# A change to a kernel

A Trainium2 kernel in raw Bass. Each change is traced through the code before it is run; then its result is given, and at the end why.

## The inputs

From the reference program:

~~~python
D_MODEL = 1024
BATCH = 1
SEQ = 2048
DEPTH = 2
CHUNK = 64
EPS = 1e-6
NEG_INF = -1e30
S5_WIDTH = D_MODEL // 2
S5_GROUP = 16
S5_GROUPS = S5_WIDTH // S5_GROUP
S5_STATE = 64
S5_DT_MIN = 1e-3
S5_DT_MAX = 1e-1
SWA_HEAD_DIM = 64
SWA_HEADS = (D_MODEL // 2) // SWA_HEAD_DIM
SWA_KV_HEADS = 2
SWA_GROUP = SWA_HEADS // SWA_KV_HEADS
SWA_WIDTH = SWA_HEADS * SWA_HEAD_DIM
SWA_KV_WIDTH = SWA_KV_HEADS * SWA_HEAD_DIM
SWA_WINDOW = 128
WIN_CHUNKS = SWA_WINDOW // CHUNK
KEY_BLOCK = WIN_CHUNKS * CHUNK
T5_BUCKETS = 32
T5_MAX_DIST = SWA_WINDOW
EVEN_IN = 2 * S5_WIDTH + 2 * SWA_WIDTH + 2 * SWA_KV_WIDTH
EVEN_MIX = S5_WIDTH + SWA_WIDTH
GLA_HEADS = 4
GLA_DK = D_MODEL // 8
GLA_DV = D_MODEL // 4
GLA_K_WIDTH = GLA_HEADS * GLA_DK
GLA_V_WIDTH = GLA_HEADS * GLA_DV
GLA_GATE_RANK = 16
GLA_TAU = 16.0
ODD_IN = 2 * GLA_K_WIDTH + 2 * GLA_V_WIDTH + GLA_GATE_RANK
ODD_MIX = GLA_V_WIDTH
N_EVEN = (DEPTH + 1) // 2
N_ODD = DEPTH // 2
~~~

The reference program's inputs, by name, type and shape:

~~~text
x: float32 [1, 2048, 1024]
norm_w: float32 [2, 1024]
final_norm: float32 [1024]
rel_bias_table: float32 [32, 8]
ev_w_in: float32 [1, 1024, 2304]
ev_w_out: float32 [1, 1024, 1024]
s5_lam_re: float32 [1, 32, 64]
s5_lam_im: float32 [1, 32, 64]
s5_log_dt: float32 [1, 32]
s5_b_re: float32 [1, 32, 64, 16]
s5_b_im: float32 [1, 32, 64, 16]
s5_c_re: float32 [1, 32, 16, 64]
s5_c_im: float32 [1, 32, 16, 64]
s5_d: float32 [1, 512]
s5_w_glu: float32 [1, 512, 512]
s5_b_glu: float32 [1, 512]
swa_sinks: float32 [1, 8]
od_w_in: float32 [1, 1024, 3088]
od_w_out: float32 [1, 1024, 1024]
gla_w_a2: float32 [1, 16, 512]
gla_b_a: float32 [1, 512]
gla_norm: float32 [1, 1024]
~~~

## The kernel

This version passes the check below. Parts that the changes do not touch are left out, as marked.

~~~python
import math
from contextlib import ExitStack
import numpy as np
import concourse.bass as bass
from concourse import mybir
F32 = mybir.dt.float32
F32R = mybir.dt.float32r
ALU = mybir.AluOpType
ACT = mybir.ActivationFunctionType
AX_X = mybir.AxisListType.X
ds = bass.ds
LN_EXP = "natural_log_exp_and_others"
EXP_TANH = "exp_and_others"
P = 128
SEQ = 2048
# ... lines 16 to 22 left out
GRP = 16
NGRP = S5_W // GRP
ST = 64
TS = P // GRP
NC = SEQ // TS
# ... lines 28 to 63 left out
class Chain:
    def __init__(self, eng, sem):
        self.eng, self.sem, self.base, self.n, self.i, self.per = eng, sem, 0, 0, None, 0
    def value(self, k):
        return self.base + k if self.i is None else self.base + self.i * self.per + k
    def link(self, op):
        self.n += 1
        op.then_inc(self.sem, 1)
        self.eng.wait_ge(self.sem, self.value(self.n))
# ... lines 73 to 76 left out
        self.base, self.n, self.i, self.per = self.base + self.n, 0, i, per
# ... lines 78 to 81 left out
    def leave(self, count):
        self.base, self.n, self.i = self.base + count * self.per, 0, None
class Core:
# ... lines 85 to 98 left out
    def sems(self, name, n):
        return [self.sem(f"{name}{i}") for i in range(n)]
class Gate:
    def __init__(self, nc, c, base, ht_hi_at, ht_lo_at):
        at = lambda name, off, shape, dt=F32: nc.alloc_sbuf_tensor_at("glu_" + name, shape, dt, offset=base + int(off * 1024))
# ... lines 104 to 110 left out
        self.g_in, self.ga_in, self.att_in = c.sems("glu_g_in", 3), c.sems("glu_ga_in", NB), c.sems("glu_att_in", NB)
# ... lines 112 to 116 left out
cols = lambda b: slice(b * BLK, (b + 1) * BLK)
by_step = lambda ap: ap.rearrange("p (c s) -> p s c", s=TS)
in_steps = lambda ap: ap.rearrange("p (s c) -> p s c", s=TS)
# ... lines 120 to 132 left out
def by_state(a):
# ... lines 134 to 136 left out
    dt = np.broadcast_to(a["s5_log_dt"], (ST, NGRP))
    dt = np.concatenate([twice(dt), pairs(dt)], axis=1)
    skip = np.zeros((P, 48), np.float32)
    skip[0:GRP, 0:NGRP] = a["s5_d"].reshape(NGRP, GRP).T
# ... lines 141 to 151 left out
def even_layer(nc, prm, scr, ht_hi, ht_lo, cst, base, glu):
# ... lines 153 to 162 left out
    NQ = NGRP // 2
    TB = 16
    S_IN, S_OUT = (lambda s: 40 + 3 * s), (lambda s: 43 + 3 * s)
    A0 = 38
    LOAD_W = {8 * (g - 1) - 2 * (g in (9, 17)): g for g in range(3, N_GRP)}
    SPLIT_W = {8 * (g - 1) + 4 - 4 * (g in (9, 17)): g for g in range(3, N_GRP)}
    NCH = SEQ // CHUNK
# ... lines 170 to 175 stand in the diff
        if g == G_K:
            return scr["k_pad"][:, CHUNK + b * BLK:CHUNK + (b + 1) * BLK]
        if g == G_V:
            return scr["v_pad"][:, CHUNK + b * BLK:CHUNK + (b + 1) * BLK]
        if g < G_GA:
# ... lines 181 to 183 left out
    with ExitStack() as ctx:
        c = Core(nc, ctx, "ev_")
        K1 = 1024
        at = lambda name, off, shape, dt=F32: nc.alloc_sbuf_tensor_at("ev_" + name, shape, dt, offset=base + int(off * K1))
# ... lines 188 to 198 left out
        A = 28
        tab = at("s5_tables", A, [P, 2, 3 * P])
        cs = at("s5_cos_sin", A + 3, [P, 2, 2, NC])
        ut = at("s5_u", A + 7, [P, 2, NC])
        v_sw, v_rot = at("s5_v_swapped", A + 10, [P, NC]), at("s5_v_turned", A + 11, [P, NC])
        z, z_sw = at("s5_z", A + 12, [P, NC]), at("s5_z_swapped", A + 13, [P, NC])
        pz = at("s5_pz", A + 14, [P, NC + 1])
        e = at("s5_gelu", A + 15.25, [P, NC])
        go = at("s5_out", A + 16.25, [P, 2, NC])
# ... lines 208 to 215 stand in the diff
        bx0, bx1 = at("s5_bbar0", B + 6.25, [P, NGRP, GRP]), at("s5_bbar1", B + 8.25, [P, NGRP, GRP])
        sc_all = at("s5_of_group", B + 10.25, [P, 16, 48])
        sc = {n: sc_all[:, k] for k, n in enumerate(("dt", "lre", "lim", "d", "a", "th", "k", "r", "cos", "sin", "t1", "t2",
                                                     "wr", "wi"))}
        prod = at("s5_products", B + 13.25, [P, 4, 128])
# ... lines 221 to 234 stand in the diff
        vk = at("at_v_by_key", B + 8.5, [P, 2, P])
        bias = at("at_bias", B + 9.5, [P, 4, KEYS])
        s = at("at_scores", B + 11.5, [P, 2, 4, KEYS])
        pt = at("at_probs_turned", B + 15.5, [P, 4, P])
        o = at("at_out", B + 17.5, [P, 2, 4, 2 * CHUNK])
        th = at("gate_tanh", B + 21.5, [P, BLK])
        small = at("at_small", B + 23.5, [P, 13, 4])
# ... lines 242 to 244 left out
        table, oneh, dvec = (at("at_table", 46.75, [BUCKETS, HEADS]), at("at_onehot", A + 16.25, [BUCKETS, NREL]),
                             at("at_by_distance", A + 17.25, [HEADS, NREL]))
# ... lines 247 to 251 left out
        ps_vin = bank[0][:, 0:NC]
        ps_y = bank[0][:, NC:2 * NC]
        ps_bt = bank[2][:, 0:2 * P].rearrange("p (k t) -> p k t", k=2)
        ps_k = bank[3][0:GRP, 0:2 * P].rearrange("p (k t) -> p k t", k=2)
# ... lines 256 to 259 left out
        x_in, w_in, u_stored, stored = c.sems("x_in", XB), c.sem("w_in"), c.sems("u_stored", 2), c.sems("stored", 4)
        (made, nrow_in, ssq_done, var_done, rstd_done, xn_done, turned, hi_done, lo_done, w_hi_done, w_ready, acc_full,
         acc_free, th_done) = (c.sem(n) for n in (
            "made", "nrow_in", "ssq_done", "var_done", "rstd_done", "xn_done", "turned", "hi_done", "lo_done", "w_hi_done",
            "w_ready", "acc_full", "acc_free", "th_done"))
        (chain, pchain, prm_in, bc_in, exp_dt, a_ready, exp_r, th_ready, trig, y_ready,
         bx_ready, zero_in, bp_ready, b_turned, bm_ready, bst, cp_ready, k_done, ker_copied, ker_ready, cqst,
         cs_made) = (c.sem("s5_" + n) for n in (
# ... lines 268 to 274 stand in the diff
            "v_done", "v_swapped", "z_ready", "z_swapped", "pz_ready", "y_done", "squared", "arg_ready", "tanh_done", "g_ready"))
        g_st = c.sems("s5_g_st", 2)
        (set_in, dist_in, dist_ready, dist_sb, dist_out, bias_in, achain, s_done, m_ready, e_done, r_ready, p_ready, p_turned,
         pt_ready, v_turned, v_ready, o_done, o_read) = (c.sem("at_" + n) for n in (
            "set_in", "dist_in", "dist_ready", "dist_sb", "dist_out", "bias_in", "chain", "s_done", "m_ready", "e_done",
            "r_ready", "p_ready", "p_turned", "pt_ready", "v_turned", "v_ready", "o_done", "o_read"))
        at_in, o_st = c.sems("at_in", 2), c.sems("at_o_st", 2)
# ... lines 282 to 288 stand in the diff
                def load_x(t):
                    if t >= XB:
                        sp.wait_ge(turned, 2 * (t - XB) + 2)
                    sp.dma_start(xt[:, t % XB], prm["x"][t * P:(t + 1) * P, :]).then_inc(x_in[t % XB], 16)
# ... lines 293 to 296 left out
                def store_acc(n):
                    g, b = accs[n]
                    if g < G_K:
                        sp.wait_ge(acc_free, n + 1)
                        if b % 2 == 1:
                            h = half_of(g, b)
                            sp.dma_start(u_steps[g * P:(g + 1) * P, :, (b - 1) * GLU_C:(b + 1) * GLU_C],
                                         ustage[:, h].rearrange("p (s c) -> p s c", s=TS)).then_inc(u_stored[h], 16)
                    else:
                        sp.wait_ge(acc_free, n + 1)
                        sp.dma_start(target(g, b), stage[:, n % 4]).then_inc(stored[n % 4], 16)
                def store_bm(q):
                    dst = scr["tab"][2 * q:2 * q + 2].rearrange("g p c -> p g c")
                    sp.wait_ge(bm_ready, q + 1)
# ... lines 311 to 318 stand in the diff
                        sp.dma_start(scr["toep"][2 * q + j][:, :, AHEAD:STRIDE],
                                     ker[:, 2 * (q % 2) + j].unsqueeze(1).broadcast_to([GRP, TS, P])).then_inc(toep_st[q % 2], 16)
# ... lines 321 to 333 stand in the diff
                    sp.wait_ge(cqst, 16 * (i // 2 + 1))
                    q = i // 2
                    sp.wait_ge(toep_st[q % 2], 32 * (q // 2 + 1))
                    sp.wait_ge(zero_in, 16)
                    sp.dma_start(tab[:, j, 0:2 * P], scr["tab"][i]).then_inc(ld[j], 16)
                    shifted = scr["toep"][i].rearrange("i k c -> i (k c)")[:, AHEAD:AHEAD + TS * (STRIDE - GRP)]
                    sp.dma_start(tab[:, j, 2 * P:3 * P], shifted.rearrange("i (k c) -> k i c", k=TS)[:, :, 0:P]).then_inc(ld[j], 16)
                    sp.dma_start(cs[:, j].rearrange("p k c -> p (k c)"),
                                 scr["cs"][i].rearrange("st k c -> st (k c)").unsqueeze(0).broadcast_to([2, ST, 2 * NC])
                                 ).then_inc(ld[j], 16)
                    sp.dma_start(ut[:, j], u_steps[i * GRP:(i + 1) * GRP].rearrange("i s c -> s i c")).then_inc(ld[j], 16)
                def store_g(i):
                    sp.wait_ge(g_ready, i + 1)
                    sp.dma_start(g_steps[i * GRP:(i + 1) * GRP].rearrange("i s c -> s i c"), go[:, i % 2]
                                 ).then_inc(g_st[i % 2], 16)
                def store_zeros():
                    sp.wait_ge(zero_made, 1)
                    sp.dma_start(scr["toep"].rearrange("g i k c -> (g i k) c").rearrange("(p m) c -> p m c", p=P)[:, :, 0:AHEAD],
                                 zeros[:, 0:AHEAD].unsqueeze(1).broadcast_to([P, NGRP, AHEAD])).then_inc(zero_in, 16)
# ... lines 353 to 358 left out
                def set_attention():
                    sp.wait_ge(bst, TAB_ALL)
                    sp.wait_ge(cqst, TAB_ALL)
                    for k in range(2):
                        sp.wait_ge(toep_st[k], TOEP_ALL)
                    with nc.allow_non_contiguous_dma(reason="small parameters"):
                        sk = prm["swa_sinks"].rearrange("o (kv pair jp) -> o jp kv pair", kv=2, jp=2)
                        for jp in range(2):
                            for kv in range(2):
                                sp.dma_start(sink[jp * CHUNK:(jp + 1) * CHUNK, 2 * kv:2 * kv + 2],
                                             sk[0:1, jp, kv, :].broadcast_to([CHUNK, 2])).then_inc(set_in, 16)
                def spread_distances():
                    sp.wait_ge(dist_sb, 1)
                    sp.dma_start(scr["dist"].rearrange("(h q m) -> h q m", h=HEADS, q=CHUNK),
                                 dvec[:].unsqueeze(1).broadcast_to([HEADS, CHUNK, NREL])).then_inc(dist_out, 16)
# ... lines 374 to 413 left out
                def load_g(b):
                    for k in range(2):
                        sp.wait_ge(g_st[k], 16 * (NGRP // 2))
# ... lines 417 to 420 left out
                sp.dma_start(cst["ident"][:], prm["ident"]).then_inc(ident_in, 16)
                load_w(0)
                sp.dma_start(nrow[:], prm["norm_w"][0].rearrange("(o d) -> o d", o=1).broadcast_to([P, D])).then_inc(nrow_in, 16)
# ... lines 424 to 436 left out
                for p in range(12, p_end):
# ... lines 438 to 459 left out
                    if p == TB + 2 * NQ + 5:
# ... lines 461 to 463 left out
                    if p == TB + 5:
                        spread_distances()
                    if p == TB + 2 * NQ + 13:
# ... lines 467 to 489 left out
                for k in range(2):
                    sp.wait_ge(g_st[k], 16 * (NGRP // 2))
                    sp.wait_ge(o_st[k], 16 * (NT // 2))
            @block.gpsimd
            def _(pool):
# ... lines 495 to 499 left out
                def inverse(t):
                    pool.wait_ge(ssq_done, t + 1)
                    g.tensor_tensor(var[:, t:t + 1], ssq[:, t:t + 1], eps, ALU.add).then_inc(var_done, 1)
                    pool.wait_ge(var_done, t + 1)
                    g.tensor_tensor(rstd[:, t:t + 1], var[:, t:t + 1], half, ALU.pow).then_inc(rstd_done, 1)
                def cmul(out, a, b, n):
# ... lines 506 to 509 left out
                    ch.link(g.tensor_tensor(t[3], a[1], b[0], ALU.mult))
                    ch.mark(g.tensor_tensor(out[0], t[0], t[1], ALU.subtract))
                    ch.link(g.tensor_tensor(out[1], t[2], t[3], ALU.add))
                def powers(tr, ti, count):
                    one = lambda t, n: t[:, :, n:n + 1]
                    n = 1
                    while n < count:
                        w = (one(tr, n).broadcast_to([P, 16, n]), one(ti, n).broadcast_to([P, 16, n]))
                        cmul((tr[:, :, n + 1:2 * n + 1], ti[:, :, n + 1:2 * n + 1]), (tr[:, :, 1:n + 1], ti[:, :, 1:n + 1]), w, n)
                        n *= 2
                        yield
                def turns():
                    pair = lambda n: sc_all[:, n, 32:48].unsqueeze(2)
                    names = ("dt", "lre", "lim", "d", "a", "th", "k", "r", "cos", "sin", "t1", "t2", "wr", "wi")
# ... lines 524 to 526 left out
                    a, b = (col("cos"), col("sin")), (col("t1"), col("t2"))
                    for step in range(3):
                        dst = (one(fine_r, 1), one(fine_i, 1)) if step == 2 else b
                        cmul(dst, a, a, 1)
                        a, b = b, a
                        yield
                    for tr, ti in ((fine_r, fine_i), (crs_r, crs_i)):
                        ch.mark(g.memset(tr[:, :, 0], 1.0))
                        ch.link(g.memset(ti[:, :, 0], 0.0))
                    yield from powers(fine_r, fine_i, 16)
                    cm = lambda o_, i_: g.tensor_tensor(o_, i_, one(fine_r, 0), ALU.mult)
                    ch.mark(cm(one(crs_r, 1), one(fine_r, 16)))
                    ch.link(cm(one(crs_i, 1), one(fine_i, 16)))
                    yield
                    yield from powers(crs_r, crs_i, 8)
                    cmul((crs_r[:, :, 9:16], crs_i[:, :, 9:16]), (crs_r[:, :, 1:8], crs_i[:, :, 1:8]),
                         (one(crs_r, 8).broadcast_to([P, 16, 7]), one(crs_i, 8).broadcast_to([P, 16, 7])), 7)
                    yield
                def cos_sin(r):
                    shape = [P, 2, 16, 16]
                    q = slice(2 * r, 2 * r + 2)
                    if r == 0:
# ... lines 549 to 560 stand in the diff
                    ch.link(g.tensor_tensor(cos, cos, tmp, ALU.subtract))
                    ch.link(g.tensor_tensor(tmp, ci, fr, ALU.mult))
                    g.tensor_tensor(sin, sin, tmp, ALU.add).then_inc(cs_made, 1)
                rest = turns()
                for t in range(NT):
# ... lines 566 to 578 left out
            def _(act):
# ... lines 580 to 582 left out
                def load_bc():
                    act.dma_start(y01[:].rearrange("p k g i -> p k (g i)"), prm["s5_c"]).then_inc(bc_in, 16)
                    for to, src in ((b0, prm["s5_b"][0]), (bx1, prm["s5_b"][1])):
# ... lines 586 to 596 left out
                def split(g):
                    act.wait_ge(w_in, 16 * (g + 1))
                    if g >= 2:
                        act.wait_ge(acc_full, last_of[g - 2] + 1)
                    a.copy(w_hi[g % 2][:], w_raw[:]).then_inc(w_hi_done, 1)
                def evacuate(n):
                    g, b = accs[n]
                    act.wait_ge(acc_full, n + 1)
                    if g < G_K:
# ... lines 606 to 610 left out
                        out = ustage[:, h].rearrange("p (s c) -> p c s", s=TS)[:, b % 2 * GLU_C:(b % 2 + 1) * GLU_C, :]
                        a.copy(out, acc[n % 3][:].rearrange("p (c s) -> p c s", s=TS)).then_inc(acc_free, 1)
# ... lines 613 to 622 left out
                def exp_group_step():
                    act.wait_ge(prm_in, 16)
                    a.activation(sc["dt"], sc["dt"], ACT.Exp).then_inc(exp_dt, 1)
                def exp_decay():
                    act.wait_ge(a_ready, 1)
                    a.activation(sc["r"], sc["a"], ACT.Exp).then_inc(exp_r, 1)
                    a.activation(r8[:], sc["a"], ACT.Exp, scale=float(TS)).then_inc(exp_r, 1)
                def sines():
                    act.wait_ge(th_ready, 1)
                    a.activation(sc["sin"], sc["th"], ACT.Sin).then_inc(trig, 1)
                    a.activation(sc["cos"], sc["t1"], ACT.Sin).then_inc(trig, 1)
                    a.preload_act_table_set(EXP_TANH)
                def copy_bm(q):
                    act.wait_ge(b_turned, q + 1)
                    if q:
                        act.wait_ge(bst, 16 * q)
                    a.copy(bm[:], ps_bt).then_inc(bm_ready, 1)
                def copy_ker(q):
                    act.wait_ge(k_done, q + 1)
                    if q >= 2:
                        act.wait_ge(toep_st[q % 2], 32 * (q // 2))
                    a.copy(ker[:, 2 * (q % 2):2 * (q % 2) + 2], ps_k).then_inc(ker_copied, 1)
# ... lines 645 to 656 left out
                def gelu_square(i):
                    act.wait_ge(y_done, i + 1)
                    act.wait_ge(v_done, min(i + 2, NGRP))
# ... lines 660 to 753 left out
            def _(dve):
# ... lines 755 to 757 left out
                tt = lambda o_, a, b, op: ch.link(d.tensor_tensor(o_, a, b, op))
                ts = lambda o_, a, x, y, q, r=ALU.bypass: ch.link(d.tensor_scalar(o_, a, x, y, q, r))
# ... lines 760 to 765 left out
                def lower(t):
                    for h in range(2):
                        dve.wait_ge(hi_done, 2 * t + h + 1)
                        sl = (slice(None), slice(4 * h, 4 * h + 4), slice(t * P, (t + 1) * P))
                        d.tensor_tensor(ht_lo[sl], x_pt[2 * (t % 2) + h], ht_hi.ap().bitcast(F32)[sl],
                                        ALU.subtract).then_inc(lo_done, 1)
                def cmul(out, a, b, n):
                    t = [prod[:, k, 0:NGRP * n].rearrange("p (g m) -> p g m", m=n) for k in range(4)]
# ... lines 774 to 776 left out
                    ch.link(d.tensor_tensor(t[3], a[1], b[0], ALU.mult))
                    ch.mark(d.tensor_tensor(out[0], t[0], t[1], ALU.subtract))
                    ch.link(d.tensor_tensor(out[1], t[2], t[3], ALU.add))
                def set_up():
                    f = sc
                    dve.wait_ge(prm_in, 16)
                    ts(f["lre"], f["lre"], -1e-4, None, ALU.min)
                    yield
# ... lines 785 to 789 left out
                    ts(f["k"], f["th"], 1.0 / (2.0 * math.pi), big, ALU.mult, ALU.add)
                    ts(f["k"], f["k"], -big, None, ALU.add)
                    yield
                    for part in two_pi_parts():
                        ch.link(d.scalar_tensor_tensor(f["th"], f["k"], -part, f["th"], ALU.mult, ALU.add))
                    top = 3.1415925
                    ts(f["th"], f["th"], top, -top, ALU.min, ALU.max)
                    ts(f["t1"], f["th"], math.pi / 2, None, ALU.add)
                    ts(f["t2"], f["t1"], math.pi, -2.0 * math.pi, ALU.is_gt, ALU.mult)
                    tt(f["t1"], f["t1"], f["t2"], ALU.add)
                    ts(f["t1"], f["t1"], top, -top, ALU.min, ALU.max)
                    dve.sem_inc(th_ready, 1)
                    yield
                    g = slice(0, NGRP)
# ... lines 804 to 806 left out
                    tt(w["wr"], w["wr"], w["wi"], ALU.add)
                    ch.link(d.reciprocal(w["k"], w["wr"]))
                    yield
                    yield
# ... lines 811 to 815 left out
                    ch.mark(d.tensor_tensor(pr[:, :, 1], w["r"], w["cos"], ALU.mult))
                    tt(pi[:, :, 1], w["r"], w["sin"], ALU.mult)
                    yield
                    n = 1
                    while n < TS:
                        m = (pr[:, :, n:n + 1].broadcast_to([P, NGRP, n]), pi[:, :, n:n + 1].broadcast_to([P, NGRP, n]))
                        cmul((pr[:, :, n + 1:2 * n + 1], pi[:, :, n + 1:2 * n + 1]), (pr[:, :, 1:n + 1], pi[:, :, 1:n + 1]), m, n)
                        n *= 2
                        yield
                    t1, t2 = prod[:, 0, 0:NGRP], prod[:, 1, 0:NGRP]
                    ts(w["a"], pr[:, :, 1], -1.0, None, ALU.add)
                    ch.mark(d.tensor_tensor(t1, w["a"], w["lre"], ALU.mult))
                    tt(t2, pi[:, :, 1], w["lim"], ALU.mult)
                    tt(t1, t1, t2, ALU.add)
                    tt(w["wr"], t1, w["k"], ALU.mult)
                    yield
                    ch.mark(d.tensor_tensor(t1, pi[:, :, 1], w["lre"], ALU.mult))
                    tt(t2, w["a"], w["lim"], ALU.mult)
                    tt(t1, t1, t2, ALU.subtract)
                    tt(w["wi"], t1, w["k"], ALU.mult)
                    yield
                    dve.wait_ge(bc_in, 48)
                    ts(bx1[0:ST], bx1[0:ST], -1.0, None, ALU.mult)
                    full = [P, NGRP, GRP]
                    wr, wi = (w[n].unsqueeze(2).broadcast_to(full) for n in ("wr", "wi"))
                    ch.mark(d.tensor_tensor(bx0[:], b0[:], wr, ALU.mult))
                    tt(bt[:], bx1[:], wi, ALU.mult)
                    yield
                    tt(bx0[:], bx0[:], bt[:], ALU.add)
                    ch.mark(d.tensor_tensor(bt[:], b0[:], wi, ALU.mult))
                    tt(bx1[:], bx1[:], wr, ALU.mult)
                    yield
# ... lines 848 to 886 stand in the diff
                def silu(n):
                    r = silu_of(n)
                    dve.wait_ge(th_done, r + 1)
                    dve.wait_ge(stored[n % 4], 16 * (n // 4 - 4))
                    d.scalar_tensor_tensor(stage[:, n % 4], th[:], 1.0, acc[n % 3][:], ALU.add, ALU.mult).then_inc(acc_free, 1)
                def scan(i):
                    j = i % 2
                    cos, sin = cs[:, j, 0], cs[:, j, 1]
                    dve.wait_ge(v_swapped, 2 * i + 2)
                    ch.mark(d.tensor_tensor(v_rot[:], ps_vin, cos, ALU.mult))
                    tt(v_sw[:], v_sw[:], sin, ALU.mult)
                    tt(v_rot[:], v_rot[:], v_sw[:], ALU.add)
                    d.tensor_tensor_scan(z[:], r8[:, i:i + 1].broadcast_to([P, NC]), v_rot[:], 0.0, ALU.mult,
                                         ALU.add).then_inc(z_ready, 1)
                def turn_back(i):
                    j = i % 2
                    cos, sin = cs[:, j, 0], cs[:, j, 1]
# ... lines 904 to 906 left out
                    ch.mark(d.tensor_tensor(pz[:, 1:], z[:], cos, ALU.mult))
                    tt(z_sw[:], z_sw[:], sin, ALU.mult)
                    d.tensor_tensor(pz[:, 1:], pz[:, 1:], z_sw[:], ALU.add).then_inc(pz_ready, 1)
                def gelu_arg(i):
                    dve.wait_ge(squared, i + 1)
                    d.scalar_tensor_tensor(e[:], e[:], 1.0, ps_y, ALU.add, ALU.mult).then_inc(arg_ready, 1)
                def gelu_out(i):
# ... lines 914 to 918 left out
                    d.scalar_tensor_tensor(go[:, i % 2], e[:], 1.0, ps_y, ALU.add, ALU.mult).then_inc(g_ready, 1)
# ... lines 920 to 922 left out
                def maxima(n):
# ... lines 924 to 930 left out
                    ach.link(d.scalar_tensor_tensor(by_kv(s[:, b]), pair_of_banks[:, :, 0:2 * KEYS], DH ** -0.5, by_kv(bias[:]), ALU.mult, ALU.add))
                    if n == 0:
                        ach.link(d.memset(s[:, b, :, 0:CHUNK], -1e30))
                    ach.link(d.tensor_reduce(mx[:, b], s[:, b], AX_X, ALU.max))
                    ach.link(d.tensor_tensor(mx[:, b], mx[:, b], sink, ALU.max))
                    ach.mark(d.tensor_tensor(sd[:, b], sink, mx[:, b], ALU.subtract))
                    ach.link(d.tensor_scalar(mmx[:, b], mx[:, b], -1.0, None, ALU.mult))
                    dve.sem_inc(m_ready, 1)
                def sums(n):
                    b = n % 2
                    dve.wait_ge(e_done, 2 * n + 2)
                    ach.link(d.tensor_tensor(sm[:, b], sm[:, b], es[:, b], ALU.add))
# ... lines 943 to 952 left out
                split(0)
# ... lines 954 to 956 left out
                for t in range(NT):
# ... lines 958 to 960 left out
                    if t == 0:
                        split(1)
# ... lines 963 to 967 left out
                for p in range(12, p_end):
                    n = p // 2
                    i = stream_at(p, S_OUT(0) + 2)
                    if i is not None:
                        gelu_out(i)
                    i = stream_at(p, S_OUT(0) + 1)
                    if i is not None:
# ... lines 975 to 978 left out
                    if c_ is not None:
                        sums(c_)
                    c_ = chunk_at(p, 2 * A0 + 4)
                    if c_ is not None:
                        take(c_)
                    c_ = chunk_at(p, 2 * A0)
                    if c_ is not None:
                        maxima(c_)
                    if p == 15:
# ... lines 988 to 1005 stand in the diff
                        turn_back(i)
                    i = stream_at(p, S_IN(0))
                    if i is not None:
                        scan(i)
                    if p == TB + 3:
# ... lines 1011 to 1023 left out
            def _(pe):
                ident = cst["ident"]
                def turn_x(t):
# ... lines 1027 to 1029 left out
                    for h in range(2):
                        for k in range(4):
                            m = pe.transpose(x_pt[2 * (t % 2) + h][:, k], xt[:, t % XB, (4 * h + k) * P:(4 * h + k + 1) * P], ident[:])
                        m.then_inc(turned, 1)
                def products(n, k0):
                    g, b = accs[n]
                    t = slice(b * BLK, (b + 1) * BLK)
                    j = g % 2
                    for k in range(k0, k0 + KT // 2):
                        for r, (w, h) in enumerate(((w_hi, ht_hi), (w_lo, ht_hi), (w_hi, ht_lo))):
                            mm = pe.matmul(acc[n % 3][:], w[j][:, k, :], h[:, k, t], start=(k == 0 and r == 0),
# ... lines 1041 to 1058 stand in the diff
                    j = i % 2
                    pe.wait_ge(ld[j], 64 * (i // 2 + 1))
                    if i:
                        pe.wait_ge(z_ready, i)
                    pe.matmul(ps_vin, tab[:, j, 0:P], ut[:, j], start=True, stop=True).then_inc(v_done, 1)
                def outputs(i):
# ... lines 1065 to 1069 left out
                    pe.matmul(ps_y, tab[:, j, P:2 * P], pz[:, 0:NC], start=False, stop=True).then_inc(y_done, 1)
# ... lines 1071 to 1073 left out
                def scores(n):
# ... lines 1075 to 1081 left out
                    for pr in range(2):
                        for kv in range(2):
                            dims = slice(kv * DH, (kv + 1) * DH)
# ... lines 1085 to 1087 left out
                def turn_v(n):
# ... lines 1089 to 1093 left out
                    pe.transpose(ps_v, vt[:, u % 2, k * CHUNK:k * CHUNK + P], ident[:]).then_inc(v_turned, 1)
                def turn_p(n):
# ... lines 1096 to 1098 left out
                    for k in range(4):
                        m = pe.transpose(ps_p[:, k], s[:, n % 2, k], ident[:])
# ... lines 1101 to 1110 left out
                pe.wait_ge(ident_in, 16)
                for t in range(5):
                    turn_x(t)
                for p in range(p_end):
# ... lines 1115 to 1129 left out
                    q = batch_at(p, TB + 1)
                    if q is not None:
                        turn_b(q)
                    q = batch_at(p, TB + 2)
                    if q is not None:
                        taps(q)
                    i = stream_at(p, S_OUT(0))
                    if i is not None:
                        outputs(i)
                    i = stream_at(p, S_IN(0))
                    if i is not None:
                        inputs(i)
                    if p == TB + 2:
                        distances()
                    c_ = chunk_at(p, 2 * A0 + 4)
                    if c_ is not None:
# ... lines 1146 to 1155 left out
def gates_output_odd(nc, prm, scr, out, ht_hi, ht_lo, ht_hi_at, ht_lo_at, cst, base, glu):
# ... lines 1157 to 1178 left out
    with ExitStack() as ctx:
        c = Core(nc, ctx, "odd_")
        K1 = 1024
        at = lambda name, off, shape, dt=F32: nc.alloc_sbuf_tensor_at("odd_" + name, shape, dt, offset=base + int(off * K1))
# ... lines 1183 to 1232 left out
        w_in, stored, la_stored = c.sems("w_in", 2), c.sems("stored", 4), c.sems("la_stored", 2)
        x_in, gl_stored = c.sems("gl_x_in", 2), c.sems("gl_stored", 2)
# ... lines 1235 to 1242 left out
        wo_in = c.sems("wo_in", KT)
        g_in, ga_in, att_in, gg_done, am_done = glu.g_in, glu.ga_in, glu.att_in, glu.gg_done, glu.am_done
        g_hi_done, g_lo_done, wg_lo_done, half_b = glu.g_hi_done, glu.g_lo_done, glu.w_lo_done, glu.half_b
        xo_in, x1_stored, mid_in, low_in = c.sems("xo_in", 2), c.sems("x1_stored", 2), c.sem("mid_prm_in"), c.sem("low_in")
# ... lines 1247 to 1252 left out
        wf_in, mix_in, xf_in, f_stored = c.sems("wf_in", KT), c.sems("mf_in", 2), c.sems("xf_in", 2), c.sems("f_stored", 2)
# ... lines 1254 to 1267 left out
        with nc.Block() as block:
            @block.sync
            def _(sp):
# ... lines 1271 to 1389 left out
                for n in range(n_slots):
# ... lines 1391 to 1411 left out
                    if n == 95:
                        load_xf(0)
                        load_xf(1)
                        sp.dma_start(fn, prm["final_norm"].rearrange("(o d) -> o d", o=1).broadcast_to([P, D])).then_inc(fn_in, 16)
# ... lines 1416 to 1433 left out
            def _(pool):
# ... lines 1435 to 1449 left out
                def inverse_out(m):
                    j = m % 2
                    pool.wait_ge(osq_done, m + 1)
                    g.tensor_tensor(ovar[:, j:j + 1], oss[:, j:j + 1], eps, ALU.add).then_inc(ovar_done, 1)
# ... lines 1454 to 1478 left out
                def inverse(m):
                    j = m % 2
                    pool.wait_ge(ss_done, m + 1)
                    g.tensor_tensor(var[:, j:j + 1], ss[:, j:j + 1], eps, ALU.add).then_inc(var_done, 1)
# ... lines 1483 to 1490 left out
                for t in range(NT):
                    j = t % 2
                    pool.wait_ge(f_sq, t + 1)
                    g.tensor_tensor(fvar[:, j:j + 1], fss[:, j:j + 1], eps, ALU.add).then_inc(f_var, 1)
# ... lines 1495 to 1497 left out
            def _(act):
# ... lines 1499 to 1569 left out
                def split(g):
                    act.wait_ge(w_in[g % 2], 16 * ((g + 1) // 2))
                    if g >= 3:
                        act.wait_ge(acc_full, last_of[g - 2] + 1)
                    s.copy(w_hi[g % 2][:], w_raw[:, g % 2]).then_inc(w_hi_done, 1)
# ... lines 1575 to 1656 left out
            def _(dve):
                v = nc.vector
                def split(g):
                    dve.wait_ge(w_hi_done, g)
                    v.tensor_tensor(w_lo[g % 2][:], w_raw[:, g % 2], w_hi[g % 2].ap().bitcast(F32),
                                    ALU.subtract).then_inc(w_ready, 1)
# ... lines 1663 to 1678 left out
                def gate_min(k):
# ... lines 1680 to 1683 left out
                    v.tensor_scalar(gm[:, j], ps_z[h], ga_b[:, h:h + 1], 0.0, ALU.add, ALU.min).then_inc(m_done, 1)
# ... lines 1685 to 1689 left out
                def cumulate(i):
# ... lines 1691 to 1693 left out
                    v.tensor_tensor_scan(cum[:], reset[:], x4[:, i % 2, 2], 0.0, ALU.mult, ALU.add).then_inc(cum_done, 1)
# ... lines 1695 to 1711 left out
                def advance(m):
# ... lines 1713 to 1718 left out
                    else:
                        dve.wait_ge(s_parts, 4 * (i + 1))
                        dve.wait_ge(state_ready, m)
                        v.scalar_tensor_tensor(state[:], state[:], dec[:, i % 2, m % 2:m % 2 + 1], ps_s[m % 2],
                                               ALU.mult, ALU.add).then_inc(state_ready, 1)
# ... lines 1724 to 1735 left out
                def mixed(i):
# ... lines 1737 to 1740 left out
                    v.scalar_tensor_tensor(t, t, 1.0, raw_lo[:, q, cols(b)], ALU.add, ALU.mult).then_inc(mixf_done, 1)
# ... lines 1742 to 1755 left out
                def residual(m):
# ... lines 1757 to 1759 left out
                    for q in range(2):
                        half_row = slice(q * BLK, (q + 1) * BLK)
                        v.tensor_tensor(xo[j][:, half_row], out_acc[2 * j + q][:], xo[j][:, half_row], ALU.add).then_inc(x1_done, 1)
# ... lines 1763 to 1853 left out
                for t in range(NT):
                    j = t % 2
                    dve.wait_ge(xf_in[j], 16 * (t // 2 + 1))
                    for q in range(2):
                        dve.wait_ge(f_full, 2 * t + q + 1)
                        part = slice(q * BLK, (q + 1) * BLK)
                        v.tensor_tensor(xt[:, j, part], facc[2 * j + q], xt[:, j, part], ALU.add).then_inc(x_done, 1)
# ... lines 1861 to 1866 left out
            def _(pe):
                ident = cst["ident"]
# ... lines 1869 to 1942 left out
                def first(m):
# ... lines 1944 to 1956 left out
                    pe.transpose(ps_kv[:, 2], x4[:, s, 4, t], ident[:]).then_inc(kv_done, 1)
# ... lines 1958 to 1973 left out
                def third(m):
# ... lines 1975 to 1979 left out
                    pe.transpose(ps_t[:, 1], on[:, j, P:DV], ident[:]).then_inc(t_done, 1)
# ... lines 1981 to 2022 left out
def hybrid_trunk(nc, prm, out):
# ... lines 2024 to 2035 left out
    with ExitStack() as ctx:
        c = Core(nc, ctx)
        cst = {"ident": c.sb("const_ident", [P, P])}
# ... lines 2039 to 2043 left out
        base = -(-nc.sbuf_base // 32) * 32
# ... lines 2045 to 2069 left out
~~~

## The check

Each version is built for the chip and then run in the instruction-level simulator with its race detector on. The run must end, and the outputs must be finite and agree with the reference within bounds. A version can fail by a data race, a semaphore race, a deadlock, NaN or inf, wrong values, a read of memory that it has not written, or a refusal by the build. The simulator fills memory that was never written with NaN and refuses most reads of bytes that still belong to an earlier tile.

## Change 1, to the kernel above

~~~diff
--- before.py
+++ after.py
@@ -170,6 +170,7 @@
     p_end = 2 * n_acc + 4
     stream_at = lambda p, base: (p - base) // 3 if (p - base) % 3 == 0 and 0 <= (p - base) // 3 < NGRP else None
     batch_at = lambda p, base: (p - base) // 2 if (p - base) % 2 == 0 and 0 <= (p - base) // 2 < NQ else None
+    fours_at = lambda p, base: (p - base) // 4 if (p - base) % 4 == 0 and 0 <= (p - base) // 4 < NQ // 2 else None
     chunk_at = lambda p, base: (p - base) // 2 if (p - base) % 2 == 0 and 0 <= (p - base) // 2 < NCH else None
     def target(g, b):
         t = slice(b * BLK, (b + 1) * BLK)
@@ -208,8 +209,8 @@
         xt = at("x_tile", A, [P, XB, D])
         nrow = at("norm_rows", A + 12, [P, D])
         junk = at("x_squares", A + 16, [P, D], mybir.dt.bfloat16)
-        cst_ = at("s5_cs_made", A, [P, 2, 2, 2, NC])
-        cst_t = at("s5_cs_tmp", A + 8, [P, 2, NC])
+        cst_ = [at(f"s5_cs_made{j}", A + 4 * j, [P, 2, 2, NC]) for j in range(3)]
+        cst_t = at("s5_cs_tmp", A + 12, [P, 2, NC])
         B = 47.25
         pw_r, pw_i = at("s5_pow_r", B, [P, NGRP, TS + 1]), at("s5_pow_i", B + 1.125, [P, NGRP, TS + 1])
         y01 = at("s5_cT", B + 2.25, [P, 2, NGRP, GRP])
@@ -221,14 +222,13 @@
         pprod = at("s5_turn_products", B + 15.25, [P, 4, 128])
         fine_r, fine_i = at("s5_fine_r", B + 17.25, [P, 16, 17]), at("s5_fine_i", B + 18.3125, [P, 16, 17])
         crs_r, crs_i = at("s5_coarse_r", B + 19.375, [P, 16, 16]), at("s5_coarse_i", B + 20.375, [P, 16, 16])
-        b0 = at("s5_b0", B + 23.5, [P, NGRP, GRP])
-        bt = at("s5_b_tmp", B + 25.5, [P, NGRP, GRP])
-        bp = at("s5_bpow", B + 21.5, [P, 2, TS, GRP])
-        bpt = at("s5_pow_tmp", B + 22.5, [P, 2, TS + 1, GRP])
-        cp = at("s5_cpow", B + 23.625, [P, 2, TS + 1, GRP])
-        bm = at("s5_bmat", B + 25.75, [P, 2, P])
-        ker = at("s5_kernel", B + 27.75, [GRP, 4, P])
-        dia = at("s5_skip", B + 29.75, [GRP, 2, GRP])
+        b0 = at("s5_b0", B + 21.5, [P, NGRP, GRP])
+        bt = at("s5_b_tmp", B + 23.5, [P, NGRP, GRP])
+        bp = at("s5_bpow", B + 21.5, [P, 4, TS, GRP])
+        bpt = at("s5_pow_tmp", B + 23.5, [P, 4, TS + 1, GRP])
+        cp = at("s5_cpow", B + 25.75, [P, 4, TS + 1, GRP])
+        bm = at("s5_bmat", B + 30, [P, 2, P])
+        ker = at("s5_kernel", B + 13.25, [GRP, 4, P])
         W = 2 * CHUNK + CHUNK
         qt = at("at_q", B, [P, 2, 2, 4, CHUNK])
         kt, vt = at("at_keys", B + 4, [P, 2, W]), at("at_v", B + 7, [P, 2, W])
@@ -268,7 +268,7 @@
             "chain", "pchain", "prm_in", "bc_in", "exp_dt", "a_ready", "exp_r", "th_ready", "trig",
             "y_ready", "bx_ready", "zero_in", "bp_ready", "b_turned", "bm_ready", "bst", "cp_ready",
             "k_done", "ker_copied", "ker_ready", "cqst", "cs_made"))
-        cs_st, toep_st = c.sems("s5_cs_st", 2), c.sems("s5_toep_st", 2)
+        cs_st, toep_st = c.sems("s5_cs_st", 3), c.sems("s5_toep_st", 2)
         ld, zero_made = c.sems("s5_ld", 2), c.sem("s5_zero_made")
         ident_in, pad_in = c.sem("ident_in"), c.sem("pad_in")
         (v_done, v_swapped, z_ready, z_swapped, pz_ready, y_done, squared, arg_ready, tanh_done, g_ready) = (c.sem("s5_" + n) for n in (
@@ -282,7 +282,7 @@
         steps = lambda ap: ap.rearrange("g p t -> (g p) t").rearrange("d (s c) -> d s c", s=TS)
         u_steps, g_steps = steps(scr["u"]), scr["g"].rearrange("d (s c) -> d s c", s=TS)
         silu_of = lambda n: n - N_GATE0
-        CS_ALL, TAB_ALL, TOEP_ALL = 16 * 8, 16 * NQ, 32 * (NQ // 2)
+        TAB_ALL, TOEP_ALL = 16 * NQ, 32 * (NQ // 2)
         with nc.Block() as block:
             @block.sync
             def _(sp):
@@ -311,8 +311,8 @@
                     sp.dma_start(dst[:, :, 0:P], bm[:]).then_inc(bst, 16)
                 def store_cp(q):
                     dst = scr["tab"][2 * q:2 * q + 2].rearrange("g p c -> p g c")
-                    sp.wait_ge(cp_ready, q + 1)
-                    sp.dma_start(dst[:, :, P:2 * P], cp[:, :, 1:, :].rearrange("p g s i -> p g (s i)")).then_inc(cqst, 16)
+                    sp.wait_ge(cp_ready, q // 2 + 1)
+                    sp.dma_start(dst[:, :, P:2 * P], cp[:, 2 * (q % 2):2 * (q % 2) + 2, 1:, :].rearrange("p g s i -> p g (s i)")).then_inc(cqst, 16)
                 def store_toep(q):
                     sp.wait_ge(ker_ready, q + 1)
                     for j in range(2):
@@ -321,13 +321,14 @@
                 def store_cs(r):
                     sp.wait_ge(cs_made, r + 1)
                     dst = scr["cs"][4 * r:4 * r + 4].rearrange("(q two) st k c -> (two st) q (k c)", two=2)
-                    sp.dma_start(dst, cst_[:, r % 2].rearrange("p q k c -> p q (k c)")).then_inc(cs_st[r % 2], 16)
+                    sp.dma_start(dst, cst_[r % 3][:].rearrange("p q k c -> p q (k c)")).then_inc(cs_st[r % 3], 16)
                 def load_stream(i):
                     j = i % 2
                     if i == 0:
                         for k in range(2):
                             sp.wait_ge(u_stored[k], 64)
-                            sp.wait_ge(cs_st[k], CS_ALL // 2)
+                        for k in range(3):
+                            sp.wait_ge(cs_st[k], 16 * len(range(k, 8, 3)))
                     if i >= 2:
                         sp.wait_ge(y_done, i - 1)
                     sp.wait_ge(bst, 16 * (i // 2 + 1))
@@ -549,12 +550,12 @@
                         pool.wait_ge(turned, 2 * NT)
                     else:
                         pool.wait_ge(cs_made, r)
-                    if r >= 2:
-                        pool.wait_ge(cs_st[r % 2], 16 * (r // 2))
+                    if r >= 3:
+                        pool.wait_ge(cs_st[r % 3], 16 * (r // 3))
                     fr, fi = (t[:, q, 0:16].unsqueeze(2).broadcast_to(shape) for t in (fine_r, fine_i))
                     cr, ci = (t[:, q].unsqueeze(3).broadcast_to(shape) for t in (crs_r, crs_i))
                     split = lambda ap: ap.rearrange("p g (a b) -> p g a b", a=16)
-                    cos, sin, tmp = split(cst_[:, r % 2, :, 0]), split(cst_[:, r % 2, :, 1]), split(cst_t[:])
+                    cos, sin, tmp = split(cst_[r % 3][:, :, 0]), split(cst_[r % 3][:, :, 1]), split(cst_t[:])
                     ch.mark(g.tensor_tensor(cos, cr, fr, ALU.mult))
                     ch.link(g.tensor_tensor(tmp, ci, fi, ALU.mult))
                     ch.mark(g.tensor_tensor(sin, cr, fi, ALU.mult))
@@ -848,39 +849,36 @@
                     tt(bx1[:], bx1[:], bt[:], ALU.subtract)
                     dve.sem_inc(bx_ready, 1)
                     yield
-                def powers_of_b(q):
-                    g = slice(2 * q, 2 * q + 2)
-                    sh = [P, 2, TS, GRP]
-                    if q:
-                        dve.wait_ge(b_turned, q)
-                        dve.wait_ge(cp_ready, q)
+                def powers_of_b(m):
+                    g = slice(4 * m, 4 * m + 4)
+                    sh = [P, 4, TS, GRP]
+                    if m:
+                        dve.wait_ge(b_turned, 2 * m)
+                        dve.wait_ge(cp_ready, m)
                     back = lambda t: t[:, g, TS - 1::-1].unsqueeze(3).broadcast_to(sh)
                     ch.mark(d.tensor_tensor(bp[:], back(pw_r), bx0[:, g].unsqueeze(2).broadcast_to(sh), ALU.mult))
                     tt(bpt[:, :, 0:TS], back(pw_i), bx1[:, g].unsqueeze(2).broadcast_to(sh), ALU.mult)
                     d.tensor_tensor(bp[:], bp[:], bpt[:, :, 0:TS], ALU.add).then_inc(bp_ready, 1)
-                def powers_of_c(q):
-                    g = slice(2 * q, 2 * q + 2)
-                    dve.wait_ge(bp_ready, q + 1)
-                    if q:
-                        dve.wait_ge(cqst, 16 * q)
-                        dve.wait_ge(k_done, q)
+                def powers_of_c(m):
+                    g = slice(4 * m, 4 * m + 4)
+                    dve.wait_ge(bp_ready, m + 1)
+                    if m:
+                        dve.wait_ge(cqst, 32 * m)
+                        dve.wait_ge(k_done, 2 * m)
                     else:
                         dve.wait_ge(y_ready, 2)
-                    sh = [P, 2, TS + 1, GRP]
+                    sh = [P, 4, TS + 1, GRP]
                     pw = lambda t: t[:, g].unsqueeze(3).broadcast_to(sh)
                     yy = lambda k: y01[:, k, g].unsqueeze(2).broadcast_to(sh)
                     ch.mark(d.tensor_tensor(cp[:], pw(pw_r), yy(0), ALU.mult))
                     tt(bpt[:], pw(pw_i), yy(1), ALU.mult)
                     d.tensor_tensor(cp[:], cp[:], bpt[:], ALU.add).then_inc(cp_ready, 1)
                 def skip(q):
-                    k = ker[:, 2 * (q % 2):2 * (q % 2) + 2, 0:GRP]
-                    sh = [GRP, 2, GRP]
-                    if q:
-                        dve.wait_ge(ker_ready, q)
-                    ch.link(d.tensor_tensor(dia[:], cst["ident"][0:GRP, 0:GRP].unsqueeze(1).broadcast_to(sh),
-                                            sc["d"][0:GRP, 2 * q:2 * q + 2].unsqueeze(2).broadcast_to(sh), ALU.mult))
                     dve.wait_ge(ker_copied, q + 1)
-                    d.tensor_tensor(k, k, dia[:], ALU.add).then_inc(ker_ready, 1)
+                    for k in range(2):
+                        ops = d.scalar_tensor_tensor(ker[:, 2 * (q % 2) + k, 0:GRP], cst["ident"][0:GRP, 0:GRP],
+                                                     sc["d"][0:GRP, 2 * q + k:2 * q + k + 1], ps_k[:, k, 0:GRP], ALU.mult, ALU.add)
+                    ops.then_inc(ker_ready, 1)
                 def split(g):
                     dve.wait_ge(w_hi_done, g + 1)
                     d.tensor_tensor(w_lo[g % 2][:], w_raw[:], w_hi[g % 2].ap().bitcast(F32), ALU.subtract).then_inc(w_ready, 1)
@@ -988,18 +986,18 @@
                         split(2)
                     if p - 1 in SPLIT_W:
                         split(SPLIT_W[p - 1])
-                    q = batch_at(p, TB)
-                    if q is not None:
-                        powers_of_b(q)
-                    q = batch_at(p, TB + 1)
-                    if q is not None:
-                        powers_of_c(q)
+                    m = fours_at(p, TB)
+                    if m is not None:
+                        powers_of_b(m)
+                    m = fours_at(p, TB + 1)
+                    if m is not None:
+                        powers_of_c(m)
                     q = batch_at(p, TB + 3)
                     if q is not None:
                         skip(q)
                     if p == S_IN(0) - 3:
-                        for k in range(2):
-                            dve.wait_ge(cs_st[k], CS_ALL // 2)
+                        for k in range(3):
+                            dve.wait_ge(cs_st[k], 16 * len(range(k, 8, 3)))
                         ch.link(d.memset(pz[:], 0.0))
                     i = stream_at(p, S_IN(0) + 1)
                     if i is not None:
@@ -1041,18 +1039,18 @@
                                            stop=(k == KT - 1 and r == 2))
                     return mm
                 def turn_b(q):
-                    pe.wait_ge(bp_ready, q + 1)
+                    pe.wait_ge(bp_ready, q // 2 + 1)
                     if q:
                         pe.wait_ge(bm_ready, q)
                     for k in range(2):
-                        m = pe.transpose(ps_bt[:, k], bp[:, k].rearrange("p s i -> p (s i)"), ident[:])
+                        m = pe.transpose(ps_bt[:, k], bp[:, 2 * (q % 2) + k].rearrange("p s i -> p (s i)"), ident[:])
                     m.then_inc(b_turned, 1)
                 def taps(q):
-                    pe.wait_ge(cp_ready, q + 1)
+                    pe.wait_ge(cp_ready, q // 2 + 1)
                     if q:
-                        pe.wait_ge(ker_copied, q)
+                        pe.wait_ge(ker_ready, q)
                     for k in range(2):
-                        m = pe.matmul(ps_k[:, k], bx0[:, 2 * q + k], cp[:, k, 0:TS, :].rearrange("p s i -> p (s i)"),
+                        m = pe.matmul(ps_k[:, k], bx0[:, 2 * q + k], cp[:, 2 * (q % 2) + k, 0:TS, :].rearrange("p s i -> p (s i)"),
                                       start=True, stop=True)
                     m.then_inc(k_done, 1)
                 def inputs(i):
~~~

### Trace

1. The hunks in order.
   - `fours_at`: fires at p = base + 4m, m < 8.
   - `cst_` becomes three 4 KiB tensors at A, A+4, A+8; `cst_t` moves to A+12.
   - `b0`, `bt`, `bp`, `bpt`, `cp`, `bm`, `ker` move or grow; `dia` goes.
   - `cs_st` gets three semaphores; `CS_ALL` goes.
   - `store_cp` waits `cp_ready` q//2+1 and slices `cp`.
   - `store_cs`, `load_stream`, `cos_sin` rotate by 3.
   - `powers_of_b`, `powers_of_c` take four groups per trip; `skip` reads `ps_k` (bank 3) directly.
   - The DVE schedule and its `cs_st` wait change.
   - `turn_b`, `taps` index halves; `taps` waits `ker_ready`.

2. Space at A. NC = 2048/8 = 256, so each `cst_` is 2·2·256·4 = 4096 B: 28–32, 32–36, 36–40 KiB. `cst_t` is 2 KiB at 40–42. Earlier owners are `xt` (A to A+12) and `nrow` (A+12 to A+16). Can Pool overwrite `nrow` while it is read? `cos_sin(0)` waits `turned` for 2·NT, and a tile is turned only after normalisation has used `nrow`, so this closes. Later owners are `ut`, `v_sw`, `v_rot`, `z`, `z_sw`. They are written only after `load_stream(0)`, which waits all three `cs_st`, or after v_done, which needs `ld`. The `pz` memset starts at A+14, exactly where `cst_t` ends, and follows the DVE `cs_st` waits.

3. Counts of `cs_st`. len(range(k, 8, 3)) is 3, 3, 2, giving 48, 48, 32. Rounds 0, 3, 6 use [0]; 1, 4, 7 use [1]; 2, 5 use [2]. Round 3 waits [0] ≥ 16, round 5 waits [2] ≥ 16, round 7 waits [1] ≥ 32. Each names exactly the previous store from that slot. The shared `cst_t` is guarded by `cs_made` ≥ r. Rotation is sound.

4. Space at B, offsets from 47.25. `b0` 21.5–23.5, `bt` 23.5–25.5, `bp` 4·8·16·4 = 2 KiB at 21.5–23.5, `bpt` 4·9·16·4 = 2304 B at 23.5–25.75, `cp` 25.75–28, `bm` 30–31, `ker` 13.25–15.25. `bp` lies on `b0` and `bpt` on `bt`: can trip 0 destroy live inputs? The final reads of both in `set_up` end in `tt`, which links and waits before `bx_ready`, so DVE has them complete. The top grows from 29.875 to 31 KiB; the other allocations there are left out, and the total cannot be formed.

5. `ker` now lies on `prod` and, later, on `s` (11.5–15.5). DVE's last use of `prod` precedes `cp_ready`, then `taps`, `k_done`, and ACT's `copy_ker`: ordered. For `s`, the first writer is `maxima(0)` at p = 76. `set_attention` makes SP wait `toep_st` for TOEP_ALL before issuing the sink DMAs. The same operation that writes `s` reads `bias`, whose bytes overlay `bx1` and `sc_all`, so its load also has to follow DVE's last reads of those two. The exact wait lines in `maxima` are left out; the printed lines are consistent with order.

6. `powers_of_b(m)`, p = 16+4m. m = 0 needs nothing. m = 1 waits `b_turned` ≥ 2 (turn_b(1), PE p = 19) and `cp_ready` ≥ 1, which covers `bpt`. m = 7 waits 14 and 7. PE's `turn_b(q)` waits q//2+1: q = 0, 1 wait 1; q = 15 waits 8. Slice 2(q%2)+k is group 2q+k minus 4m. Correct.

7. `powers_of_c(m)`, p = 17+4m. m = 1 waits `cqst` ≥ 32 and `k_done` ≥ 2, both readers of `cp`. taps(1) sits at PE p = 20, before DVE p = 21. m = 7 waits 224 and 14. Patterns are partition plus three free dimensions, and y01 and pw broadcast over the right axes.

8. Are two `store_cp` DMAs now in flight on one `cqst`? Yes: stores 2m and 2m+1 can both go after `cp_ready` m+1. The Trainium skill warns that with two in flight on one semaphore a middle value may mix their partial increments. Which waits use an odd multiple of 16? `load_stream(i)` waits 16·(i//2+1): i = 0 wants 16, i = 4 wants 48, i = 28 wants 240. Stream 0's input is at p = 40, by when SP should have issued stores to about q = 9 (the issue lines are left out). Each pass of `cp_ready` ≥ m+1 carries DVE's `cqst` ≥ 32m, so 16 and 48 are long settled. For i = 28, stores 14 and 15 are the unordered pair, but `set_attention` waits TAB_ALL = 256 on SP, and stream 28 belongs near p = 124, long after the table stage ends near p = 50. DVE waits only at multiples of 32. The mix has no wait that it can fool, on these positions.

9. `skip`. The ACT copy fills all of `ker`'s half, then `ker_copied` q+1 releases DVE, which writes columns 0:16 as ident·d + `ps_k`. The operands are legal: one PSUM tensor, an SBUF tensor, a [16,1] pointer scalar, all starting at partition 0. The value equals the old sum. Can PE overwrite bank 3 under the DVE read? `taps(q)` waits `ker_ready` ≥ q, replacing `ker_copied`, so DVE is finished. Only the k = 1 operation increments; the Trainium skill calls the VectorE queue strict FIFO, and that operation follows k = 0 without sharing bytes, so its completion covers both.

10. Does the new `ker_ready` wait close a cycle? taps(1) at PE p = 20 needs skip(0) at DVE p = 19, which needs copy_ker(0) after taps(0) at PE p = 18. Then powers_of_c(1) at DVE p = 21 needs taps(1). At m = 7: skip(12) at 43, taps(13) at 44, c(7) at 45. Always forward. The dropped `ker_ready` wait in `skip` protected only `dia`; reuse of `ker` is covered by `toep_st` in `copy_ker`.

11. Maxima of `bp_ready` and `cp_ready` are now 8. Every printed wait on them was halved; a left-out one cannot be judged. `th` (21.5–23.5) overlays only `bp`, whose last reader turn_b(15) precedes ACT's copy_bm(15).

12. No fault follows from the printed lines. The riskiest access is the paired `store_cp` on `cqst`, closed by DVE's `cqst` ≥ 32·m carried through `cp_ready` and by the TAB_ALL wait. Remaining doubt lies in unseen allocations near B+30. The forecast is a pass.

Verdict before the run: it passes the check (chance of passing: 75 in 100).

### Result

The version passed the check. It also gave the right result on a Trainium2 chip.

## Why change 1 passed

A near version read memory that it had not written, or went out of bounds:

~~~text
RuntimeError: Attempt to read data for sbuf tensor ev_s5_skip_115 (id: 76) accessed memory that's potentially conflicting with
  - ev_s5_bmat_113 (line 188, 
~~~

From that version to this one:

~~~diff
--- before.py
+++ after.py
@@ -230,5 +230,4 @@
         bm = at("s5_bmat", B + 30, [P, 2, P])
         ker = at("s5_kernel", B + 13.25, [GRP, 4, P])
-        dia = at("s5_skip", 76, [GRP, NGRP, GRP])
         W = 2 * CHUNK + CHUNK
         qt = at("at_q", B, [P, 2, 2, 4, CHUNK])
@@ -837,9 +836,4 @@
                     tt(w["wi"], t1, w["k"], ALU.mult)
                     yield
-                    sh = [GRP, NGRP, GRP]
-                    dve.wait_ge(ident_in, 16)
-                    ch.link(d.tensor_tensor(dia[:], cst["ident"][0:GRP, 0:GRP].unsqueeze(1).broadcast_to(sh),
-                                            f["d"][0:GRP, 0:NGRP].unsqueeze(2).broadcast_to(sh), ALU.mult))
-                    yield
                     dve.wait_ge(bc_in, 48)
                     ts(bx1[0:ST], bx1[0:ST], -1.0, None, ALU.mult)
@@ -882,6 +876,8 @@
                 def skip(q):
                     dve.wait_ge(ker_copied, q + 1)
-                    d.tensor_tensor(ker[:, 2 * (q % 2):2 * (q % 2) + 2, 0:GRP], ps_k[:, :, 0:GRP], dia[:, 2 * q:2 * q + 2],
-                                    ALU.add).then_inc(ker_ready, 1)
+                    for k in range(2):
+                        ops = d.scalar_tensor_tensor(ker[:, 2 * (q % 2) + k, 0:GRP], cst["ident"][0:GRP, 0:GRP],
+                                                     sc["d"][0:GRP, 2 * q + k:2 * q + k + 1], ps_k[:, k, 0:GRP], ALU.mult, ALU.add)
+                    ops.then_inc(ker_ready, 1)
                 def split(g):
                     dve.wait_ge(w_hi_done, g + 1)
~~~

The change packs the S5 scratch tightly, so it could most easily have broken through two live tensors sharing bytes. `bm` at `B + 30` holds 2·128·4 = 1024 B, which is 77.25 to 78.25 KiB past `base`.

The near version also kept `dia` at 76 with 32·16·4 = 2048 B, 76 to 78 KiB, so the two share 77.25 to 78. It filled `dia` once in `set_up` and read it in every `skip(q)`, while `copy_bm` wrote `bm` in between. The message names this pair: a read of `ev_s5_skip` conflicting with `ev_s5_bmat`.

The passing version has no such tensor. `skip` takes `cst["ident"]`, `sc["d"]` and `ps_k` directly in `scalar_tensor_tensor`. `sc_all` ends at B + 13.25, exactly where `ker` begins, so the `d` values survive.

That form makes DVE read PSUM, and `pe.wait_ge(ker_ready, q)` in `taps` keeps the next matmul off `ps_k` until the read is done. Deleting that wait is not run.

The deciding rule comes from the message: the simulator refuses most reads of bytes that another tensor holds.

The trace in hindsight. Step 9 has the form that decided it: `skip` writes ident·d + `ps_k` and reads no `dia`. Step 4's byte ranges recount correctly, but it never linked the removal of `dia` to `bm`'s place.

Step 4 is false in "The final reads of both in set_up end in `tt`": `b0`'s last read is `ch.mark(d.tensor_tensor(bt[:], b0[:], wi, ALU.mult))`; a linked `tt` follows it. Step 11 is false in "`th` (21.5–23.5) overlays only `bp`": `b0` is at 21.5 to 23.5 too, though dead by then. Step 2's list "Later owners are `ut`, `v_sw`, `v_rot`, `z`, `z_sw`" is incomplete: `tab` (A to A+3) and `cs` (A+3 to A+7) also lie on the first two `cst_` tensors, and the DMAs in `load_stream` that fill them come after its three `cs_st` waits.

Step 2 (`nrow` and turning), step 5 (`maxima`), step 8 (SP issue positions, the place of `set_attention`) and step 11 (the `th` writer) rested on left-out lines. The run settles the doubt about allocations near B + 30 in the simulator.

To carry over. When scratch tensors are moved to hand-set offsets, add up each one's bytes from the common base, mixed absolute and relative offsets included, and check that a table filled once shares none with a buffer rewritten between its reads. Where a copy is replaced by a direct PSUM read, check that the next matmul waits for that reader.
